# A change to a kernel

A Trainium2 kernel in Tile. Each change is traced through the code before it is run; then its result is given, and at the end why.

## The inputs

From the reference program:

~~~python
D_MODEL = 1024
BATCH = 1
SEQ = 512
DEPTH = 2
N_A = max(1, DEPTH // 2)
N_B = DEPTH - N_A
HGRN_HEADS = 8
HGRN_DK = D_MODEL // HGRN_HEADS
HGRN_DV = D_MODEL // HGRN_HEADS
HGRN_FDIM = HGRN_HEADS * HGRN_DK
HGRN_CHUNK = 16
SB_HEADS = 8
SB_HEAD_DIM = 128
SB_DIM = SB_HEADS * SB_HEAD_DIM
SB_QBLOCK = 128
PEER_HEADS = 4
PEER_NKEYS = 128
PEER_N = PEER_NKEYS * PEER_NKEYS
PEER_DK = 256
PEER_TOPK = 16
PEER_TOKEN_BLOCK = 128
NORM_EPS = 1e-6
DEPTH_2 = 1
H_A = 4
DK_A = 128
DV_A = 128
W_A = H_A * DV_A
CONV_W = 4
CHUNK = 64
H_B = 4
R_KV = 128
DV_B = 128
W_B = H_B * DV_B
H_IDX = 8
D_IDX = 64
TOPK_MAX = 256
Q_BLOCK = 128
N_BUCKETS = 32
MAX_EXACT = 16
MAX_DIST = 128
EPS = 1e-6
SPLITS = (3 * W_A, W_A, H_A, H_A, H_B * R_KV, R_KV, W_B, H_IDX * D_IDX, D_IDX, H_IDX)
SPLIT_OFFSETS = (3072 // 2, 2048, 2052, 2056, 2568, 2696, 3208, 3720, 3784)
D_IN = 3792
_drawn_inputs = setup_inputs
def setup_inputs(seed=0):
    out = dict(first_inputs(seed))
    for name, value in second_inputs(seed + 1).items():
        if name != "x":
            out[name + "_2"] = value
    return out
def setup_inputs(seed=0):
    import zlib
    import numpy as np
    out = dict(_drawn_inputs(seed))
    spreads = {}
    factors = {'norm_mix_g': 5.547,
     'norm_ffn_g': 11.333,
     'hgrn_lb_logits': 3.596,
     'hgrn_onorm_g': 7.281,
     'kv_ada_b': 5.399,
     'kv_norm_g': 7.911,
     'final_norm_g': 2.695,
     'b_ada_2': 4.402,
     'g_gdn_2': 27.914,
     'g_kv_2': 8.0,
     'rel_bias_2': 2.828,
     'g_post_2': 10.834}
    for name, (base, spread) in spreads.items():
        noise = np.random.default_rng([zlib.crc32(name.encode()), seed]).standard_normal(out[name].shape)
        drawn = base * np.exp(spread * noise) if base else spread * noise
        out[name] = __import__('jax').numpy.asarray(drawn.astype(out[name].dtype))
    for name, factor in factors.items():
        out[name] = (out[name] * factor).astype(out[name].dtype)
    return out
~~~

## The kernel

This version passes the check below. Parts that the changes do not touch are left out, as marked.

~~~python
import math
from contextlib import ExitStack
import numpy as np
import concourse.bass as bass
import concourse.tile as tile
from concourse import mybir
from concourse._compat import with_exitstack
F = mybir.dt.float32
BF = mybir.dt.bfloat16
I32 = mybir.dt.int32
U32 = mybir.dt.uint32
AF = mybir.ActivationFunctionType
OP = mybir.AluOpType
AX = mybir.AxisListType
PSUM = bass.MemoryType.PSUM
DRAM = bass.MemoryType.DRAM
D = 1024
KC = 8
NB = 4
EPS = 1e-6
NEG = -1e30
MARK = -3e38
GATHER_BUFS = 8
SPREAD = 1.05
UNITS = {(0, 0): 186, (0, 2): 224, (1, 0): 220, (1, 2): 430}
ADA_PACE = 1
W_BUFS = 4
ARENA = 56 * 256
PE_SLOTS = {(0, 0): 16, (0, 1): 16, (0, 2): 24, (0, 3): 24, (1, 0): 24, (1, 1): 24, (1, 2): 16, (1, 3): 16}
def constants():
    i = np.arange(128)
    r, c = i[:, None], i[None, :]
    f = lambda m: np.asarray(m, np.float32)
    one = np.ones((128, 128), np.float32)
    parts = [
        ("ident", f(r == c)),
        ("anti", f(r + c == 127)),
        ("ones", one),
        ("ntri", -f(r >= c)),
        ("nones", -one),
        ("before", f(r < c)),
    ]
    same = lambda n: (r // n) == (c // n)
    parts.append(("hg0", f(same(16) & (r <= c))))
    for lv, m in enumerate((16, 32, 64)):
        parts.append((f"hg{lv + 1}", f(same(2 * m) & (r % (2 * m) < m) & (c % (2 * m) >= m))))
    parts.append(("tri64", f(same(64) & (r <= c))))
    parts.append(("same64", f(same(64))))
    for lv, m in enumerate((1, 2, 4, 8, 16, 32)):
        parts.append((f"inv{lv}", f(same(2 * m) & (r % (2 * m) < m) & (c % (2 * m) >= m))))
    parts.append(("negm", np.where(c <= r, 0.0, NEG).astype(np.float32)))
    parts.append(("nafter", np.where(r >= c, NEG, 0.0).astype(np.float32)))
    parts.append(("scan", np.tile(f(np.arange(512) % 16 != 0), (128, 1))))
    parts.append(("iota", np.tile(f(np.arange(16)), (128, 1))))
    parts = dict(parts)
    at, cols = {}, 0
    order = ["ident", "ones", "iota", "hg0", "hg1", "hg2", "hg3", "scan", "ntri", "nones", "before", "nafter", "anti", "tri64",
             "same64", "inv0", "inv1", "inv2", "inv3", "inv4", "inv5", "negm"]
    for n in order:
        at[n] = (cols, parts[n].shape[1])
        cols += parts[n].shape[1]
    main = np.ascontiguousarray(np.concatenate([parts[n] for n in order], 1))
    n = np.maximum(np.arange(640) - 127, 0)
    nf = np.maximum(n, 1).astype(np.float32)
    large = 16 + (np.log(nf / np.float32(16)) / np.float32(math.log(8.0)) * np.float32(16)).astype(np.int32)
    bucket = np.where(n < 16, n, np.minimum(large, 31))
    onehot = f(np.arange(32)[:, None] == bucket[None, :])
    return main, at, np.ascontiguousarray(onehot)
def interleave(*gens):
    live = list(gens)
    while live:
        for g in list(live):
            try:
                yield next(g)
            except StopIteration:
                live.remove(g)
def run(g):
    for _ in g:
        pass
@with_exitstack
def kernel_body(ctx: ExitStack, tc: tile.TileContext, a, at, out, dump=None, stop=None):
    nc = tc.nc
    ctx.enter_context(tc.manual_schedule(engines={mybir.EngineType.SP}))
    sb = ctx.enter_context(tc.tile_pool(name="sb", bufs=1))
    ps = ctx.enter_context(tc.tile_pool(name="ps", bufs=1, space=PSUM))
    dr = ctx.enter_context(tc.tile_pool(name="dr", bufs=1, space=DRAM))
    V, A, T, G, SP = nc.vector, nc.scalar, nc.tensor, nc.gpsimd, nc.sync
    def S(name, shape, dt=F, bufs=1, tag=None):
        if dump is not None:
            n = int(np.prod(shape[1:])) * (2 if dt == BF else 4)
            o = dump.get(tag or name, (0, 0))
            dump[tag or name] = (max(o[0], n), max(o[1], bufs))
        return sb.tile(list(shape), dt, name=name, tag=tag or name, bufs=bufs)
    def t2():
        return S("t2", [128, 512], bufs=10)
    def s1(n=1):
        return S("s1", [128, n], bufs=16, tag="s1" if n == 1 else f"s{n}")
    def mmt():
        return ps.tile([128, 512], F, name="mm", bufs=2)
    def axt():
        return ps.tile([128, 512], F, name="ax", bufs=2)
    def pot():
        return ps.tile([128, 512], F, name="po", bufs=2)
    LNEXP, SIGM, GELU = "natural_log_exp_and_others", "sigmoid_and_others", "gelu_and_others"
    SETS = {AF.Exp: LNEXP, AF.Ln: LNEXP, AF.Sigmoid: SIGM, AF.Gelu: GELU}
    table = {"set": None, "load": None, "ops": []}
    after = mybir.DependencyInfo(mybir.DependencyClass.NoSync, mybir.DependencyReason.DATA)
    def act(out_, in_, fn, **kw):
        s = SETS.get(fn)
        if s and table["set"] != s:
            ld = A.preload_act_table_set(s)
            for i in table["ops"]:
                tc.add_manual_dep(ld.ins, i.ins.name, after, reason="table")
            table.update(set=s, load=ld, ops=[])
        i = A.activation(out_, in_, fn, **kw)
        if s:
            tc.add_manual_dep(i.ins, table["load"].ins.name, after, reason="table")
            table["ops"].append(i)
    def mm(o, lhsT, rhs, start=True, stop=True, **kw):
        T.matmul(o, lhsT, rhs, start=start, stop=stop, **kw)
    def tt(o, x, y, op):
        V.tensor_tensor(o, x, y, op=op)
    def ts(o, x, s, op, s2=None, op2=None):
        if op2 is None:
            V.tensor_scalar(o, x, s, None, op0=op)
        else:
            V.tensor_scalar(o, x, s, s2, op0=op, op1=op2)
    def stt(o, x, s, y, op, op2, **kw):
        V.scalar_tensor_tensor(o, x, s, y, op0=op, op1=op2, **kw)
    def four(p):
        return p.rearrange("p (a b) -> p a b", a=4)
    def each(m):
        return m.unsqueeze(1).to_broadcast([128, 4, 128])
    def b3(ap, n):
        return ap.unsqueeze(2).to_broadcast([ap.shape[0], ap.shape[1], n])
    def piece(name, i):
        o, n = at["pieces"][name][i]
        t = S("w", [128, KC, 256], bufs=W_BUFS)[:, :, :n]
        SP.dma_start(t, a[name][o:o + 128 * KC * n].rearrange("(p k n) -> p k n", p=128, k=KC))
        return t
    arena = S("arena", [128, ARENA])
    def AR(kb, *shape, dt=F):
        o, n = int(kb * 256), int(np.prod(shape))
        assert o + n <= ARENA, (kb, shape)
        v = arena[:, o:o + n]
        if dt != F:
            v = v.bitcast(dt)
        if len(shape) == 2:
            v = v.rearrange("p (a b) -> p a b", a=shape[0])
        elif len(shape) == 3:
            v = v.rearrange("p (a b c) -> p a b c", a=shape[0], b=shape[1])
        return v
    C = {}
    def load_constants(names, dst, q):
        c0 = at[names[0]][0]
        c1 = sum(at[names[-1]])
        q.dma_start(dst[:, :c1 - c0], a["cst"][:, c0:c1])
        for n in names:
            o, w = at[n]
            C[n] = dst[:, o - c0:o - c0 + w]
    eps = S("eps", [128, 1])
    one = S("one", [128, 1])
    H = [S(f"h{b}", [128, D]) for b in range(NB)]
# ... lines 164 to 166 left out
    SP.dma_start(cols, a["vec"])
    load_constants(["ident", "ones", "iota"], S("cst", [128, 272]), A)
    ident = C["ident"]
    SP.dma_start(H[0], x_rows[0:128])
    vecs = {n: cols[:, o:o + w] for n, (o, w) in at["vecs"].items()}
    def rms(src, n, scale=None):
        junk = S("junk", [128, D], BF)
        ss = s1()
        act(junk[:, :n], src, AF.Square, accum_out=ss)
        ln = s1()
        act(ln, ss, AF.Ln, scale=1.0 / n, bias=eps)
        r = s1()
        act(r, ln, AF.Exp, scale=-0.5)
        return r
    def norm_T(src, ga, sh, dst, t0):
        r = rms(src, D)
        dg = S("dg", [128, 128], bufs=4)
        ts(dg, ident, r, OP.mult)
        yield
        for half in range(2):
            p = mmt()
            for j in range(4):
                k = 4 * half + j
                mm(p[:, j * 128:(j + 1) * 128], src[:, k * 128:(k + 1) * 128], dg)
            for j in range(4):
                k = 4 * half + j
                act(dst[:, k, t0:t0 + 128], p[:, j * 128:(j + 1) * 128], AF.Identity,
                    scale=ga[:, k:k + 1], bias=sh[:, k:k + 1])
            yield
    def projT(p, w, c0, n, xT, Tn):
        for k in range(KC):
            mm(p[:n, :Tn], w[:, k, c0:c0 + n], xT[:, k, :Tn], k == 0, k == KC - 1)
    def proj(p, w, n, xT, t0):
        for k in range(KC):
            mm(p[:, :n], xT[:, k, t0:t0 + 128], w[:, k, :n], k == 0, k == KC - 1)
    def residual(w, xT, blks, gate):
        ws = [piece(w, q) for q in range(4)]
        for i, b in enumerate(blks):
            for half in range(2):
# ... lines 206 to 213 left out
                yield
    def ada(cact, name, i, bias, dst):
        acc = S("acc", [128, D], bufs=2)
        for k in range(KC):
# ... lines 218 to 228 left out
        yield
    def spread(cols, dst):
        for half in range(2):
            p = axt()
            for j in range(4):
                dg = S("dg", [128, 128], bufs=4)
                ts(dg, ident, cols[:, 4 * half + j:4 * half + j + 1], OP.mult)
                mm(p[:, j * 128:(j + 1) * 128], C["ones"], dg)
            A.copy(dst[:, half * 512:half * 512 + 512], p)
            yield
    mods = {}
    def gain(dst, g, scale):
        stt(dst, scale, 1.0, g, OP.add, OP.mult)
    states = AR(16, 8, 128)
    scm = [AR(20 + 2 * i, 4, 128) for i in range(2)]
    turn = {}
    def rot(name, kb, each, n, *shape):
        i = turn[name] = (turn.get(name, -1) + 1) % n
        return AR(kb + i * each, *shape)
    def hgrn_proj(hp, hT, got):
        w = piece("hgrn_w_in", 8 + hp)
        vn = rot("vn", 24, 2, 2, 2, 256)
# ... lines 251 to 266 left out
        sq, sg = t2(), t2()
# ... lines 268 to 277 left out
    def hgrn_pair(d, blks, og):
# ... lines 279 to 348 left out
        sq, rn = kk, lf
# ... lines 350 to 358 left out
        yield
    def hgrn(blks, hT, og):
        got = []
        yield from hgrn_proj(0, hT, got)
        for hp in range(4):
            now, nxt = got, []
            gens = [hgrn_pair(d, blks, og) for d in now]
            if hp < 3:
                gens.append(hgrn_proj(hp + 1, hT, nxt))
            yield from interleave(*gens)
            got = nxt
    def norm_blocks(blks, ga, sh, dst):
        for i, b in enumerate(blks):
            yield from norm_T(H[b], ga, sh, dst, i * 128)
    skT = {}
    def load_subkeys(l):
        skT[l] = S("skT", [128, 8, 128])
        A.dma_start(skT[l], a["peer_subkeys"][l])
    routed = {}
    def top16(src, w, best, idx):
        V.max(best[:, 0:8], src)
        V.max_index(idx[:, 0:8], best[:, 0:8], src)
        V.match_replace(w, best[:, 0:8], src, MARK)
        V.max(best[:, 8:16], w)
        V.max_index(idx[:, 8:16], best[:, 8:16], w)
    def route_q(l, blks, xTs, qTs):
        ws = [piece("peer_w_q", 4 * l + q) for q in range(4)]
# ... lines 386 to 393 left out
    def natural(xT):
        xn = S("xn", [128, D], bufs=2)
        for half in range(2):
            p = axt()
            for j in range(4):
                T.transpose(p[:, j * 128:(j + 1) * 128], xT[:, 4 * half + j], ident)
            A.copy(xn[:, half * 512:half * 512 + 512], p)
            yield
        return xn
    def route_pick(l, b, qT, xT, kb):
# ... lines 404 to 406 left out
        for half in range(2):
# ... lines 408 to 423 left out
        flat = S("rl", [128, 4, 16], U32)
# ... lines 425 to 448 left out
        idx = S("idx", [128, 64], I32, bufs=2)
        tt(idx, ex, ef[:, 1], OP.add)
        gt = S("gt", [128, 4, 16], bufs=2)
        tt(gt, best, best[:, :, 0:1].to_broadcast([128, 4, 16]), OP.subtract)
        act(gt, gt, AF.Exp)
        yield
        sm = S("rsm", [128, 4])
        V.tensor_reduce(sm, gt, axis=AX.X, op=OP.add)
        V.reciprocal(sm, sm)
        tt(gt, gt, b3(sm, 16), OP.mult)
        routed[l, b] = (idx, gt.rearrange("p a b -> p (a b)"), xn)
        yield
    u_rows = a["peer_u"].rearrange("l n d -> (l n) d")
    v_rows = a["peer_v"].rearrange("l n d -> (l n) d")
    def gather(rows, idx, e):
        t = S("g", [128, D], bufs=GATHER_BUFS)
        G.indirect_dma_start(out=t, out_offset=None, in_=rows,
                             in_offset=bass.IndirectOffsetOnAxis(ap=idx[:, e:e + 1], axis=0))
        return t
    def peer(l, b, g2):
        idx, gt, xn = routed[l, b]
        npe = PE_SLOTS[l, b]
        on_pe = [((e + 1) * npe) // 64 > (e * npe) // 64 for e in range(64)]
        hid = S("hid", [128, 64], bufs=2)
        w = S("pw", [128, 64], bufs=2)
        junk = S("junkd", [128, D], BF)
        for e in range(64):
            t = gather(u_rows, idx, e)
            stt(junk, t, 1.0, xn, OP.mult, OP.mult, accum_out=hid[:, e:e + 1])
            if e % 32 == 31:
                g = slice(e - 31, e + 1)
                act(w[:, g], hid[:, g], AF.Gelu)
                tt(w[:, g], w[:, g], gt[:, g], OP.mult)
            yield
        acc = S("acc", [128, D], bufs=2)
        vp = ps.tile([128, D], F, name="vp", bufs=1) if npe else None
        first_d, first_p, left = True, True, npe
        for e in range(64):
            t = gather(v_rows, idx, e)
            if on_pe[e]:
                dg = S("dgv", [128, 128], bufs=4)
                act(dg, ident, AF.Copy, scale=w[:, e:e + 1])
                left -= 1
                for half in range(2):
                    sl = slice(half * 512, half * 512 + 512)
                    mm(vp[:, sl], dg, t[:, sl], first_p, left == 0)
                first_p = False
            elif first_d:
                ts(acc, t, w[:, e:e + 1], OP.mult)
                first_d = False
            else:
                stt(acc, t, w[:, e:e + 1], acc, OP.mult, OP.add)
            yield
        if npe:
            tt(acc, acc, vp, OP.add)
        tt(acc, acc, g2, OP.mult)
        tt(H[b], H[b], acc, OP.add)
    kT = AR(0, 8, 512)
    vN = AR(16, NB, D)
    def keys_values(blks, hT):
        n = len(blks)
        Tn = 128 * n
        c0 = blks[0] * 128
        for q in range(4):
            w = piece("kv_w", q)
            for jj in range(2):
                p = mmt()
                projT(p, w, jj * 128, 128, hT, Tn)
                A.copy(kT[:, 2 * q + jj, c0:c0 + Tn], p[:, :Tn])
                yield
        for half in range(2):
            ws = [piece("kv_w", 4 + 2 * half + q) for q in range(2)]
            for i, b in enumerate(blks):
                p = mmt()
                for q in range(2):
                    proj(p[:, q * 256:(q + 1) * 256], ws[q], 256, hT, i * 128)
                    yield
                A.copy(vN[:, b, half * 512:half * 512 + 512], p)
                yield
    def queries(blks, hT, qT):
        Tn = 128 * len(blks)
        for q in range(4):
            w = piece("sb_w_q", q)
            for jj in range(2):
                p = mmt()
                projT(p, w, jj * 128, 128, hT, Tn)
                act(qT[:, 2 * q + jj, :Tn], p[:, :Tn], AF.Copy, scale=128 ** -0.5)
                yield
    def stick_head(b, h, q, o):
        n = b + 1
        N = 128 * n
# ... lines 540 to 563 left out
        for j in range(n):
            mm(p[:, :128], vN[:, j, h * 128:(h + 1) * 128], l[:, j * 128:(j + 1) * 128], j == 0, j == n - 1)
        A.copy(o, p[:, :128])
        yield
    def stick(blks, qT, oT):
        for i, b in enumerate(blks):
            for h in range(0, 8, 2):
                c = slice(i * 128, i * 128 + 128)
                yield from interleave(*[stick_head(b, hh, qT[:, hh, c], oT[:, hh, c]) for hh in (h, h + 1)])
    sec = {}
    halo = S("halo", [128, 12, 3])
    gst, ikT, ckn, ckT = AR(0, 4, 128), AR(2, 512), AR(4, NB, 128), AR(6, 512)
    hT2, up, cv = AR(23, KC, 128), AR(27, 12, 131), AR(33.25, 12, 128)
    iqT, qbT, gz, zbs = AR(39.5, 4, 128), AR(41.5, 4, 128), AR(43.5, 4, 128), AR(45.5, 4, 128)
    def flat(t):
        return t.rearrange("p a b -> p (a b)")
    def second_setup():
        for nm, src, n in (("dtb", a["dt_bias_2"][0], 4), ("nea", a["a_log_2"][0], 4), ("gkv", a["g_kv_2"][0], 128)):
            t = S(nm, [128, n])
            A.dma_start(t, src.unsqueeze(0).to_broadcast([128, n]))
            sec[nm] = t
        act(sec["nea"], sec["nea"], AF.Exp)
        ts(sec["nea"], sec["nea"], -1.0, OP.mult)
        load_constants(["tri64", "same64", "inv0", "inv1", "inv2", "inv3", "inv4", "inv5", "negm"], AR(18, 1152), A)
        load_constants(["anti"], AR(24, 128), A)
        sec["wuv"] = AR(16, 4, 128)
        A.dma_start(sec["wuv"], a["w_uv_2"][0].rearrange("h r d -> r h d"))
        t = sec["fg"] = S("fg", [128, D], bufs=2, tag="acc")
        A.dma_start(t, a["final_norm_g"].unsqueeze(0).to_broadcast([128, D]))
        V.memset(gst, 0.0)
        V.memset(halo, 0.0)
        yield
        rel = S("rel", [32, 4])
        A.dma_start(rel, a["rel_bias_2"])
        oh = AR(26, 640)[:32]
        A.dma_start(oh, a["onehot"])
        row = AR(30, 640)[:4]
        for c0, c1 in ((0, 512), (512, 640)):
            p = axt()
            mm(p[:4, :c1 - c0], rel, oh[:, c0:c1])
            A.copy(row[:, c0:c1], p[:4, :c1 - c0])
        yield
        scr = dr.tile([4, 640], F, name="bscr")
        A.dma_start(scr, row)
        R = AR(34, 4, 512)
        for h in range(4):
            A.dma_start(R[:, h], bass.AP(tensor=scr.tensor, offset=scr.offset + h * 640, ap=[[1, 128], [1, 512]]))
        sec["bias"] = AR(8, 4, 512)
        yield
        for h in range(4):
            p = axt()
            for c in range(4):
                mm(p[:, c * 128:(c + 1) * 128], R[:, h, 384 - 128 * c:512 - 128 * c], C["anti"])
            A.copy(sec["bias"][:, h], p)
            yield
    def second_norm(b):
        r = rms(H[b], D)
        stt(H[b], H[b], r, sec["fg"], OP.mult, OP.mult)
        yield
        yield from norm_T(H[b], mods["A2nd"], mods["sh2nd"], hT2, 0)
    def second_index(b, d):
        c = slice(b * 128, b * 128 + 128)
        w = piece("w_in_2", 14)
        p = mmt()
        proj(p, w, 144, hT2, 0)
        nat = d["nat"] = S("nat", [128, 144])
        A.copy(nat, p[:, :144])
        yield
        w = piece("w_in_2", 15)
        p = mmt()
        projT(p, w, 0, 128, hT2, 128)
        A.copy(ikT[:, c], p[:, :128])
        yield
        p = mmt()
        for q in range(2):
            w = piece("w_in_2", 12 + q)
            for jj in range(2):
                j = 2 * q + jj
                projT(p[:, j * 128:(j + 1) * 128], w, jj * 128, 128, hT2, 128)
                yield
        A.copy(flat(iqT), p)
        r = rms(nat[:, 0:128], 128)
        stt(ckn[:, b, :], nat[:, 0:128], r, sec["gkv"], OP.mult, OP.mult)
        yield
        p = axt()
        T.transpose(p[:, :128], ckn[:, b, :], ident)
        A.copy(ckT[:, c], p[:, :128])
        yield
    def second_rest(b, d):
        for j in range(0, 12, 2):
            w = piece("w_in_2", j // 2)
            p = mmt()
            for jj in range(2):
                projT(p[:, jj * 128:(jj + 1) * 128], w, jj * 128, 128, hT2, 128)
                yield
            A.copy(up[:, j:j + 2, 3:131], p[:, :256].rearrange("p (a b) -> p a b", a=2))
            if j == 0:
                V.tensor_copy(up[:, :, 0:3], halo)
            for jj in range(2):
                cw = vecs["conv"]
                ts(cv[:, j + jj], up[:, j + jj, 0:128], cw[:, j + jj:j + jj + 1], OP.mult)
                for tap in range(1, 4):
                    i = 12 * tap + j + jj
                    stt(cv[:, j + jj], up[:, j + jj, tap:tap + 128], cw[:, i:i + 1], cv[:, j + jj], OP.mult, OP.add)
                yield
        V.tensor_copy(halo, up[:, :, 128:131])
        for dst, at_ in ((qbT, 8), (gz, 6), (zbs, 10)):
            p = mmt()
            for q in range(2):
                w = piece("w_in_2", at_ + q)
                for jj in range(2):
                    j = 2 * q + jj
                    projT(p[:, j * 128:(j + 1) * 128], w, jj * 128, 128, hT2, 128)
                    yield
            if dst is qbT:
                A.copy(flat(dst), p)
                sg = t2()
                act(sg[:, :4], d["nat"][:, 128:132], AF.Sigmoid)
                d["beta"] = S("beta", [128, 4])
                V.tensor_copy(d["beta"], sg[:, :4])
                for j in range(0, 12, 4):
                    x = cv[:, j:j + 4]
                    sg = t2()
                    act(sg, flat(x), AF.Sigmoid)
                    tt(flat(x), flat(x), sg, OP.mult)
            else:
                sg = t2()
                act(sg, p, AF.Sigmoid)
                if dst is gz:
                    stt(flat(gz), p, vecs["g_gdn"], sg, OP.mult, OP.mult)
                else:
                    tt(flat(zbs), p, sg, OP.mult)
            yield
    def dsa_choose(b, d):
        N = 128 * (b + 1)
        iw = S("iw", [128, 8])
        ts(iw, d["nat"][:, 136:144], 8 ** -0.5 * 64 ** -0.5, OP.mult)
        sc = t2()
        for h in range(8):
            p = axt()
            r = slice(64 * (h % 2), 64 * (h % 2) + 64)
            mm(p[:, :N], iqT[r, h // 2, :], ikT[r, :N])
            rl = t2()
            act(rl[:, :N], p[:, :N], AF.Relu)
            if h:
                stt(sc[:, :N], rl[:, :N], iw[:, h:h + 1], sc[:, :N], OP.mult, OP.add)
            else:
                ts(sc[:, :N], rl[:, :N], iw[:, 0:1], OP.mult)
            yield
        if b == 0:
            d["mask"] = C["negm"]
            return
        tt(sc[:, N - 128:N], sc[:, N - 128:N], C["negm"], OP.add)
        for i in range(16):
            m8 = s1(8)
            V.max(m8, sc[:, :N])
            V.match_replace(sc[:, :N], m8, sc[:, :N], MARK)
            yield
        ts(sc[:, :N], sc[:, :N], MARK, OP.not_equal, NEG, OP.mult)
        d["mask"] = sc[:, :N]
        yield
    def dsa_attend(b, d):
        N = 128 * (b + 1)
        for h in range(4):
            p = pot()
            mm(p[:, :N], qbT[:, h], ckT[:, :N])
            l = t2()
            m, s = s1(), s1()
            stt(l[:, :N], p[:, :N], 128 ** -0.5, sec["bias"][:, h, 512 - N:], OP.mult, OP.add)
            yield
            V.tensor_tensor_reduce(out=l[:, :N], in0=l[:, :N], in1=d["mask"], op0=OP.add, op1=OP.max, scale=1.0,
                                   scalar=MARK, accum_out=m)
            ts(m, m, -1.0, OP.mult)
            yield
            act(l[:, :N], l[:, :N], AF.Exp, bias=m, accum_out=s)
            yield
            V.reciprocal(s, s)
            dg = S("dg", [128, 128], bufs=4)
            ts(dg, ident, s, OP.mult)
            yield
            p = pot()
            for j in range(b + 1):
                mm(p[:, j * 128:(j + 1) * 128], l[:, j * 128:(j + 1) * 128], dg)
            pT = t2()
            A.copy(pT[:, :N], p[:, :N])
            yield
            p = axt()
            for j in range(b + 1):
                mm(p[:, :128], ckn[:, j], pT[:, j * 128:(j + 1) * 128], j == 0, j == b)
            o = S("kn", [128, 128], bufs=2)
            A.copy(o, p[:, :128])
            yield
            mm(p[:, 128:256], sec["wuv"][:, h], o)
            tt(hT2[:, 4 + h], p[:, 128:256], zbs[:, h], OP.mult)
            yield
    def gdn(b, d):
        LT, aT, kg, dT = (AR(47.5 + 2 * i, 4, 128) for i in range(4))
        kbg, vb, wT = (AR(27 + 2 * i, 4, 128) for i in range(3))
        q, k, v = cv[:, 0:4], cv[:, 4:8], cv[:, 8:12]
        bt = d["beta"]
        for x in (q, k):
            sq = t2()
            act(sq, flat(x), AF.Square)
            p = axt()
            mm(p, C["ones"], sq)
            yield
            act(sq, p, AF.Ln, bias=eps)
            act(sq, sq, AF.Exp, scale=-0.5)
            yield
            if x is q:
                stt(flat(x), flat(x), 128 ** -0.5, sq, OP.mult, OP.mult)
            else:
                tt(flat(x), flat(x), sq, OP.mult)
        g4 = S("g4", [128, 24])
        x4, l4, g, col = g4[:, 0:4], g4[:, 4:8], g4[:, 8:12], g4[:, 12:20]
        tt(x4, d["nat"][:, 132:136], sec["dtb"], OP.add)
        act(l4, x4, AF.Abs)
        act(l4, l4, AF.Exp, scale=-1.0)
        act(l4, l4, AF.Ln, bias=one)
        stt(g, x4, 0.0, l4, OP.max, OP.add)
        tt(g, g, sec["nea"], OP.mult)
        yield
# ... lines 786 to 801 left out
        eg = t2()
        act(eg, gcr, AF.Exp)
        for h in range(4):
            ts(dT[:, h], four(gcr)[:, h], gc[:, h:h + 1], OP.subtract, 0.0, OP.min)
        yield
        act(flat(dT), flat(dT), AF.Exp)
        p = pot()
        for h in range(4):
            mm(four(p)[:, h], k[:, h], q[:, h])
        yield
        tt(dT, dT, each(C["tri64"]), OP.mult)
        tt(flat(aT), p, flat(dT), OP.mult)
        tt(flat(q), flat(q), eg, OP.mult)
        db = t2()
        tt(four(db), each(ident), b3(bt, 128), OP.mult)
        yield
        pb, p = pot(), pot()
        mm(pb, C["ones"], db)
        for h in range(4):
            mm(four(p)[:, h], k[:, h], k[:, h])
        yield
        tt(flat(dT), pb, flat(dT), OP.mult)
        tt(flat(LT), p, flat(dT), OP.mult)
        yield
        p = axt()
# ... lines 827 to 837 left out
        for lv in range(6):
# ... lines 839 to 851 left out
            Y = four(t2())
# ... lines 853 to 867 left out
        act(flat(wT), p, AF.Copy, scale=-1.0)
# ... lines 869 to 871 left out
        for c in range(2):
# ... lines 873 to 882 left out
            if b < NB - 1 or c == 0:
# ... lines 884 to 887 left out
                for h in range(4):
                    stt(gst[:, h], gst[:, h], four(eg)[:, h, 64 * c + 63:64 * c + 64], four(p)[:, h], OP.mult, OP.add)
            yield
        sq = t2()
        act(sq, po, AF.Square)
        p = axt()
        mm(p, C["ones"], sq)
        yield
        act(sq, p, AF.Ln, scale=1.0 / 128, bias=eps)
        act(sq, sq, AF.Exp, scale=-0.5)
        yield
        tt(sq, po, sq, OP.mult)
        tt(flat(hT2[:, 0:4]), sq, flat(gz), OP.mult)
        yield
    def second_out(b):
        pp, ss = [], s1(2)
        for half in range(2):
            p = mmt()
            for q in range(2):
                w = piece("w_out_2", 2 * half + q)
                proj(p[:, q * 256:(q + 1) * 256], w, 256, hT2, 0)
                yield
            junk = S("junk", [128, D], BF)
            act(junk[:, :512], p, AF.Square, accum_out=ss[:, half:half + 1])
            pp.append(p)
        r = s1()
        tt(r, ss[:, 0:1], ss[:, 1:2], OP.add)
        act(r, r, AF.Ln, scale=1.0 / D, bias=eps)
        act(r, r, AF.Exp, scale=-0.5)
        yield
        for half in range(2):
            sl = slice(half * 512, half * 512 + 512)
            tmp = t2()
            stt(tmp, pp[half], r, mods["gcolrow"][:, sl], OP.mult, OP.mult)
            tt(H[b][:, sl], H[b][:, sl], tmp, OP.add)
            A.dma_start(out_rows[b * 128:(b + 1) * 128, sl], H[b][:, sl])
            yield
    def second(b):
        d = {}
        yield from second_norm(b)
        yield from second_index(b, d)
        yield from interleave(dsa_choose(b, d), second_rest(b, d))
        yield from interleave(gdn(b, d), dsa_attend(b, d))
        yield from second_out(b)
    V.memset(eps, EPS)
    V.memset(one, 1.0)
    for t in scm:
        V.memset(t, 0.0)
    for b in range(1, NB):
        A.dma_start(H[b], x_rows[b * 128:(b + 1) * 128])
    load_constants(["hg0", "hg1", "hg2", "hg3", "scan"], AR(40, 1024), A)
    load_subkeys(0)
    cacts = {}
# ... lines 941 to 969 left out
    def ada_other(w, i, cact, bias, name):
        cols = S("m" + name, [128, 8])
        yield from ada(cact, w, i, bias[:, 8 * i:8 * i + 8], cols)
        mods[name] = cols
    def ada_rest():
# ... lines 975 to 983 left out
        mods["ada"] = True
    def row(tag, name):
        t = S(tag, [128, D], bufs=1)
        yield from spread(mods[name], t)
        mods[name + "row"] = t
    def hgrn_stage(blks):
        hT, og = AR(0, KC, 256), AR(8, KC, 256)
        yield from norm_blocks(blks, mods["A10"], mods["sh10"], hT)
        yield from hgrn(blks, hT, og)
    def hgrn_end(blks):
        yield from residual("hgrn_w_out", AR(8, KC, 256), blks, mods["g10row"])
    def queries_of(l, blks, kx, kq):
        xTs = {b: AR(kx + 4 * i, KC, 128) for i, b in enumerate(blks)}
        qTs = {b: AR(kq + 4 * i, KC, 128) for i, b in enumerate(blks)}
        yield from route_q(l, blks, xTs, qTs)
    def pick(l, b, kq, kx, kb):
        i = b % 2
        yield from route_pick(l, b, AR(kq + 4 * i, KC, 128), AR(kx + 4 * i, KC, 128), kb)
    def stick_stage(blks):
        hT, qT = AR(32, KC, 256), AR(40, KC, 256)
        yield from norm_blocks(blks, mods["Akv"], mods["shkv"], hT)
        yield from keys_values(blks, hT)
        yield from norm_blocks(blks, mods["A11"], mods["sh11"], hT)
        yield from queries(blks, hT, qT)
        yield from stick(blks, qT, qT)
        yield from residual("sb_w_out", qT, blks, mods["g11row"])
    def stick_setup():
        load_constants(["ntri", "nones", "before", "nafter"], AR(48, 512), A)
        yield
    def subkeys(l):
        load_subkeys(l)
        yield
    def chain(*makes):
        for m in makes:
            yield from m()
    def merge(main, side, total):
        n = 256
        count = done = 0
        for _ in main:
            done += 1
            want = min(done * SPREAD / n, 1.0) * total
            while side and count < want:
                if next(side, side) is side:
                    side = None
                else:
                    count += 1
        for _ in side or ():
            count += 1
        return count
    def dumpH():
        for b in range(NB):
            SP.dma_start(out_rows[b * 128:(b + 1) * 128], H[b])
    def prologue(rest):
        def until(name):
            while name not in mods:
                next(rest)
        yield from hgrn_stage([0, 1])
# ... lines 1041 to 1052 left out
    for _ in prologue(rest):
        steps += 1
        for _ in range(int(steps * ADA_PACE) - int((steps - 1) * ADA_PACE)):
            next(rest, None)
    if stop == "h0":
        for _ in rest:
            pass
        return dumpH()
    run(rest)
    units = {"prologue": steps}
    beside = {
        (0, 0): [lambda: hgrn_stage([2, 3]), lambda: hgrn_end([2, 3]), lambda: queries_of(0, [2, 3], 0, 8),
                 lambda: pick(0, 2, 8, 0, 44), lambda: pick(0, 3, 8, 0, 44)],
        (0, 2): [stick_setup, lambda: row("g1row", "g11"), lambda: stick_stage([0, 1]), lambda: subkeys(1),
                 lambda: queries_of(1, [0, 1], 32, 40), lambda: pick(1, 0, 40, 32, 50), lambda: pick(1, 1, 40, 32, 50)],
        (1, 0): [lambda: stick_stage([2, 3]), lambda: queries_of(1, [2, 3], 32, 40),
                 lambda: pick(1, 2, 40, 32, 50), lambda: pick(1, 3, 40, 32, 50)],
        (1, 2): [second_setup, lambda: row("g1row", "gcol"), lambda: second(0), lambda: second(1), lambda: second(2)],
    }
    for l in range(2):
        for b in (0, 2):
            if b == 0 and l == 1:
                run(row("g2row", "g21"))
            g2 = mods[f"g2{l}row"]
            main = chain(lambda: peer(l, b, g2), lambda: peer(l, b + 1, g2))
            units[l, b] = merge(main, chain(*beside[l, b]), UNITS[l, b])
            if stop == f"p{l}{b}":
                return dumpH()
    run(second(3))
    if dump is not None:
        dump["units"] = units
PIECES = {n: [(c, c + 256) for c in range(0, w, 256)] for n, w in (
    ("hgrn_w_in", 4096), ("hgrn_w_out", D), ("kv_w", 2 * D), ("sb_w_q", D), ("sb_w_out", D), ("peer_w_q", D),
    ("w_out_2", D))}
PIECES["w_in_2"] = [(c, c + 256) for c in (0, 256, 512, 768, 1024, 1280, 1536, 1792, 2056, 2312, 2696, 2952, 3208, 3464)]
PIECES["w_in_2"] += [(2568, 2696, 2048, 2056, 3784, 3792), (3720, 3784, 3720, 3784)]
def lay(inputs):
    v = {n: np.asarray(x) for n, x in inputs.items()}
    at = {"pieces": {}, "vecs": {}}
    for n, cuts in PIECES.items():
        parts, o = [], 0
# ... lines 1094 to 1118 left out
def build(nc, inputs, **kw):
    v, at = lay(inputs)
    arrays = {}
    args = {}
    for name, x in v.items():
        x = arrays[f"in_{name}_dram"] = np.ascontiguousarray(x)
        args[name] = nc.dram_tensor(f"in_{name}_dram", x.shape, mybir.dt.from_np(x.dtype), kind="ExternalInput").ap()
    out = nc.dram_tensor("out_0_dram", (1, 512, D), F, kind="ExternalOutput").ap()
    with tile.TileContext(nc, schedule_with_timeline_sim=True) as tc:
        kernel_body(tc, args, at, out, **kw)
    return arrays
def kernel(**inputs):
    import concourse.bacc as bacc
    from concourse.bass_utils import run_bass_kernel_spmd
    nc = bacc.Bacc("TRN2", target_bir_lowering=False, num_devices=1)
    arrays = build(nc, inputs)
    r = run_bass_kernel_spmd(nc, [arrays], core_ids=[0])
    return r.results[0]["out_0_dram"]
~~~

## The check

Each version is built for the chip and then run in the instruction-level simulator with its race detector on. The run must end, and the outputs must be finite and agree with the reference within bounds. A version can fail by a data race, a semaphore race, a deadlock, NaN or inf, wrong values, a read of memory that it has not written, or a refusal by the build. The simulator fills memory that was never written with NaN and refuses most reads of bytes that still belong to an earlier tile. Tile gives a tile its slot at its first write; tiles of one tag take their slots in the order in which the code first writes them, while other ready work may be reordered; a deadlock over slots is found when the kernel is built.

## Change 1, to the kernel above

~~~diff
--- before.py
+++ after.py
@@ -22,10 +22,11 @@
 MARK = -3e38
 GATHER_BUFS = 8
 SPREAD = 1.05
-UNITS = {(0, 0): 186, (0, 2): 224, (1, 0): 220, (1, 2): 430}
-ADA_PACE = 1
+UNITS = {(0, 0): 186, (0, 2): 224, (1, 0): 220, (1, 2): 382}
+PACE = {(0, 0): 1.05, (0, 2): 1.05, (1, 0): 1.05, (1, 2): 1.2}
+ADA_PACE = 1.0
 W_BUFS = 4
-ARENA = 56 * 256
+ARENA = 15488
 PE_SLOTS = {(0, 0): 16, (0, 1): 16, (0, 2): 24, (0, 3): 24, (1, 0): 24, (1, 1): 24, (1, 2): 16, (1, 3): 16}
 def constants():
     i = np.arange(128)
@@ -170,7 +171,7 @@
     SP.dma_start(H[0], x_rows[0:128])
     vecs = {n: cols[:, o:o + w] for n, (o, w) in at["vecs"].items()}
     def rms(src, n, scale=None):
-        junk = S("junk", [128, D], BF)
+        junk = t2().bitcast(BF)
         ss = s1()
         act(junk[:, :n], src, AF.Square, accum_out=ss)
         ln = s1()
@@ -573,8 +574,9 @@
     sec = {}
     halo = S("halo", [128, 12, 3])
     gst, ikT, ckn, ckT = AR(0, 4, 128), AR(2, 512), AR(4, NB, 128), AR(6, 512)
-    hT2, up, cv = AR(23, KC, 128), AR(27, 12, 131), AR(33.25, 12, 128)
-    iqT, qbT, gz, zbs = AR(39.5, 4, 128), AR(41.5, 4, 128), AR(43.5, 4, 128), AR(45.5, 4, 128)
+    def chain(*makes):
+        for m in makes:
+            yield from m()
     def flat(t):
         return t.rearrange("p a b -> p (a b)")
     def second_setup():
@@ -585,7 +587,7 @@
         act(sec["nea"], sec["nea"], AF.Exp)
         ts(sec["nea"], sec["nea"], -1.0, OP.mult)
         load_constants(["tri64", "same64", "inv0", "inv1", "inv2", "inv3", "inv4", "inv5", "negm"], AR(18, 1152), A)
-        load_constants(["anti"], AR(24, 128), A)
+        load_constants(["anti"], AR(23, 128), A)
         sec["wuv"] = AR(16, 4, 128)
         A.dma_start(sec["wuv"], a["w_uv_2"][0].rearrange("h r d -> r h d"))
         t = sec["fg"] = S("fg", [128, D], bufs=2, tag="acc")
@@ -616,85 +618,86 @@
                 mm(p[:, c * 128:(c + 1) * 128], R[:, h, 384 - 128 * c:512 - 128 * c], C["anti"])
             A.copy(sec["bias"][:, h], p)
             yield
-    def second_norm(b):
+    def second_norm(b, t0, hT):
         r = rms(H[b], D)
         stt(H[b], H[b], r, sec["fg"], OP.mult, OP.mult)
         yield
-        yield from norm_T(H[b], mods["A2nd"], mods["sh2nd"], hT2, 0)
-    def second_index(b, d):
-        c = slice(b * 128, b * 128 + 128)
-        w = piece("w_in_2", 14)
-        p = mmt()
-        proj(p, w, 144, hT2, 0)
-        nat = d["nat"] = S("nat", [128, 144])
-        A.copy(nat, p[:, :144])
-        yield
-        w = piece("w_in_2", 15)
-        p = mmt()
-        projT(p, w, 0, 128, hT2, 128)
-        A.copy(ikT[:, c], p[:, :128])
-        yield
-        p = mmt()
-        for q in range(2):
-            w = piece("w_in_2", 12 + q)
-            for jj in range(2):
-                j = 2 * q + jj
-                projT(p[:, j * 128:(j + 1) * 128], w, jj * 128, 128, hT2, 128)
-                yield
-        A.copy(flat(iqT), p)
-        r = rms(nat[:, 0:128], 128)
-        stt(ckn[:, b, :], nat[:, 0:128], r, sec["gkv"], OP.mult, OP.mult)
-        yield
-        p = axt()
-        T.transpose(p[:, :128], ckn[:, b, :], ident)
-        A.copy(ckT[:, c], p[:, :128])
-        yield
-    def second_rest(b, d):
+        yield from norm_T(H[b], mods["A2nd"], mods["sh2nd"], hT, t0)
+    def by_heads(hT, Tn, first):
+        m = min(512 // Tn, 4)
+        p = None
+        for j in range(4):
+            if j % 2 == 0:
+                w = piece("w_in_2", first + j // 2)
+            if j % m == 0:
+                p = mmt()
+            projT(p[:, j % m * Tn:(j % m + 1) * Tn], w, j % 2 * 128, 128, hT, Tn)
+            yield (slice(j + 1 - m, j + 1), p[:, :m * Tn]) if (j + 1) % m == 0 else None
+    def second_conv(Tn, hT, cv):
         for j in range(0, 12, 2):
             w = piece("w_in_2", j // 2)
             p = mmt()
             for jj in range(2):
-                projT(p[:, jj * 128:(jj + 1) * 128], w, jj * 128, 128, hT2, 128)
-                yield
-            A.copy(up[:, j:j + 2, 3:131], p[:, :256].rearrange("p (a b) -> p a b", a=2))
-            if j == 0:
-                V.tensor_copy(up[:, :, 0:3], halo)
+                projT(p[:, jj * Tn:(jj + 1) * Tn], w, jj * 128, 128, hT, Tn)
+                yield
+            up = rot("up", 50.375, 2.0625, 2, 2, 3 + Tn)
+            A.copy(up[:, :, 0:3], halo[:, j:j + 2])
+            A.copy(up[:, :, 3:3 + Tn], p[:, :2 * Tn].rearrange("p (a b) -> p a b", a=2))
+            A.copy(halo[:, j:j + 2], up[:, :, Tn:Tn + 3])
             for jj in range(2):
                 cw = vecs["conv"]
-                ts(cv[:, j + jj], up[:, j + jj, 0:128], cw[:, j + jj:j + jj + 1], OP.mult)
+                ts(cv[:, j + jj], up[:, jj, 0:Tn], cw[:, j + jj:j + jj + 1], OP.mult)
                 for tap in range(1, 4):
                     i = 12 * tap + j + jj
-                    stt(cv[:, j + jj], up[:, j + jj, tap:tap + 128], cw[:, i:i + 1], cv[:, j + jj], OP.mult, OP.add)
-                yield
-        V.tensor_copy(halo, up[:, :, 128:131])
-        for dst, at_ in ((qbT, 8), (gz, 6), (zbs, 10)):
-            p = mmt()
-            for q in range(2):
-                w = piece("w_in_2", at_ + q)
-                for jj in range(2):
-                    j = 2 * q + jj
-                    projT(p[:, j * 128:(j + 1) * 128], w, jj * 128, 128, hT2, 128)
-                    yield
-            if dst is qbT:
-                A.copy(flat(dst), p)
-                sg = t2()
-                act(sg[:, :4], d["nat"][:, 128:132], AF.Sigmoid)
-                d["beta"] = S("beta", [128, 4])
-                V.tensor_copy(d["beta"], sg[:, :4])
-                for j in range(0, 12, 4):
-                    x = cv[:, j:j + 4]
+                    stt(cv[:, j + jj], up[:, jj, tap:tap + Tn], cw[:, i:i + 1], cv[:, j + jj], OP.mult, OP.add)
+                yield
+    def second_silu(Tn, cv, ds):
+        for d in ds:
+            d["beta"] = S("beta", [128, 4], bufs=2)
+            act(d["beta"], d["nat"][:, 128:132], AF.Sigmoid)
+        for j in range(0, 12, 512 // Tn):
+            x = flat(cv[:, j:j + 512 // Tn])
+            sg = t2()
+            act(sg, x, AF.Sigmoid)
+            tt(x, x, sg, OP.mult)
+        yield
+    def second_small(b, t0, hT, d):
+        p = mmt()
+        proj(p, d["w"], 144, hT, t0)
+        nat = d["nat"] = S("nat", [128, 144], bufs=2)
+        A.copy(nat, p[:, :144])
+        yield
+    def second_shared(b, d):
+        nat = d["nat"]
+        r = rms(nat[:, 0:128], 128)
+        stt(ckn[:, b, :], nat[:, 0:128], r, sec["gkv"], OP.mult, OP.mult)
+        yield
+        p = axt()
+        T.transpose(p[:, :128], ckn[:, b, :], ident)
+        A.copy(ckT[:, b * 128:b * 128 + 128], p[:, :128])
+        yield
+    def second_index(c0, Tn, hT, iqT):
+        w = piece("w_in_2", 15)
+        p = mmt()
+        projT(p, w, 0, 128, hT, Tn)
+        A.copy(ikT[:, c0:c0 + Tn], p[:, :Tn])
+        yield
+        for r in by_heads(hT, Tn, 12):
+            if r:
+                A.copy(flat(iqT[:, r[0]]), r[1])
+            yield
+    def second_gates(Tn, hT, gz, zbs):
+        for dst, at_ in ((gz, 6), (zbs, 10)):
+            for r in by_heads(hT, Tn, at_):
+                if r:
                     sg = t2()
-                    act(sg, flat(x), AF.Sigmoid)
-                    tt(flat(x), flat(x), sg, OP.mult)
-            else:
-                sg = t2()
-                act(sg, p, AF.Sigmoid)
-                if dst is gz:
-                    stt(flat(gz), p, vecs["g_gdn"], sg, OP.mult, OP.mult)
-                else:
-                    tt(flat(zbs), p, sg, OP.mult)
-            yield
-    def dsa_choose(b, d):
+                    act(sg[:, :r[1].shape[1]], r[1], AF.Sigmoid)
+                    if dst is gz:
+                        stt(flat(gz[:, r[0]]), r[1], vecs["g_gdn"], sg[:, :r[1].shape[1]], OP.mult, OP.mult)
+                    else:
+                        tt(flat(zbs[:, r[0]]), r[1], sg[:, :r[1].shape[1]], OP.mult)
+                yield
+    def dsa_choose(b, d, iqT):
         N = 128 * (b + 1)
         iw = S("iw", [128, 8])
         ts(iw, d["nat"][:, 136:144], 8 ** -0.5 * 64 ** -0.5, OP.mult)
@@ -722,7 +725,7 @@
         ts(sc[:, :N], sc[:, :N], MARK, OP.not_equal, NEG, OP.mult)
         d["mask"] = sc[:, :N]
         yield
-    def dsa_attend(b, d):
+    def dsa_attend(b, d, qbT, zbs, mix):
         N = 128 * (b + 1)
         for h in range(4):
             p = pot()
@@ -754,16 +757,18 @@
             A.copy(o, p[:, :128])
             yield
             mm(p[:, 128:256], sec["wuv"][:, h], o)
-            tt(hT2[:, 4 + h], p[:, 128:256], zbs[:, h], OP.mult)
-            yield
-    def gdn(b, d):
-        LT, aT, kg, dT = (AR(47.5 + 2 * i, 4, 128) for i in range(4))
-        kbg, vb, wT = (AR(27 + 2 * i, 4, 128) for i in range(3))
+            tt(mix[:, 4 + h], p[:, 128:256], zbs[:, h], OP.mult)
+            yield
+    def gdn(b, d, cv, gz, mix):
+        LT, aT, dT = (AR(54.5 + 2 * i, 4, 128) for i in range(3))
+        more = S("skT", [128, 8, 128])
+        kg, vb = more[:, 0:4], more[:, 4:8]
+        kbg, wT = dT, LT
         q, k, v = cv[:, 0:4], cv[:, 4:8], cv[:, 8:12]
         bt = d["beta"]
         for x in (q, k):
             sq = t2()
-            act(sq, flat(x), AF.Square)
+            act(four(sq), x, AF.Square)
             p = axt()
             mm(p, C["ones"], sq)
             yield
@@ -771,9 +776,9 @@
             act(sq, sq, AF.Exp, scale=-0.5)
             yield
             if x is q:
-                stt(flat(x), flat(x), 128 ** -0.5, sq, OP.mult, OP.mult)
+                stt(x, x, 128 ** -0.5, four(sq), OP.mult, OP.mult)
             else:
-                tt(flat(x), flat(x), sq, OP.mult)
+                tt(x, x, four(sq), OP.mult)
         g4 = S("g4", [128, 24])
         x4, l4, g, col = g4[:, 0:4], g4[:, 4:8], g4[:, 8:12], g4[:, 12:20]
         tt(x4, d["nat"][:, 132:136], sec["dtb"], OP.add)
@@ -811,7 +816,7 @@
         yield
         tt(dT, dT, each(C["tri64"]), OP.mult)
         tt(flat(aT), p, flat(dT), OP.mult)
-        tt(flat(q), flat(q), eg, OP.mult)
+        tt(q, q, four(eg), OP.mult)
         db = t2()
         tt(four(db), each(ident), b3(bt, 128), OP.mult)
         yield
@@ -897,17 +902,16 @@
         act(sq, sq, AF.Exp, scale=-0.5)
         yield
         tt(sq, po, sq, OP.mult)
-        tt(flat(hT2[:, 0:4]), sq, flat(gz), OP.mult)
-        yield
-    def second_out(b):
+        tt(mix[:, 0:4], four(sq), gz, OP.mult)
+        yield
+    def second_out(b, t0, mix, ws):
         pp, ss = [], s1(2)
         for half in range(2):
             p = mmt()
             for q in range(2):
-                w = piece("w_out_2", 2 * half + q)
-                proj(p[:, q * 256:(q + 1) * 256], w, 256, hT2, 0)
-                yield
-            junk = S("junk", [128, D], BF)
+                proj(p[:, q * 256:(q + 1) * 256], ws[2 * half + q], 256, mix, t0)
+                yield
+            junk = t2().bitcast(BF)
             act(junk[:, :512], p, AF.Square, accum_out=ss[:, half:half + 1])
             pp.append(p)
         r = s1()
@@ -922,13 +926,56 @@
             tt(H[b][:, sl], H[b][:, sl], tmp, OP.add)
             A.dma_start(out_rows[b * 128:(b + 1) * 128, sl], H[b][:, sl])
             yield
-    def second(b):
-        d = {}
-        yield from second_norm(b)
-        yield from second_index(b, d)
-        yield from interleave(dsa_choose(b, d), second_rest(b, d))
-        yield from interleave(gdn(b, d), dsa_attend(b, d))
-        yield from second_out(b)
+    def second(blks):
+        n = len(blks)
+        Tn = 128 * n
+        hT, mix = AR(22.5, KC, Tn), AR(22.5 if n == 2 else 26.5, KC, Tn)
+        cv, qbT, gz, zbs = AR(30.5, 12, Tn), AR(42.5, 4, Tn), AR(46.5, 4, Tn), AR(50.5, 4, Tn)
+        iqT = AR(54.5 if n == 2 else 36.5, 4, Tn)
+        ds = [{} for _ in blks]
+        t0s = [128 * i for i in range(n)]
+        each_ = list(zip(blks, t0s, ds))
+        def of(t, t0):
+            return t[:, :, t0:t0 + 128]
+        def small():
+            for b, t0, d in each_:
+                yield from second_norm(b, t0, hT)
+            w = piece("w_in_2", 14)
+            for b, t0, d in each_:
+                d["w"] = w
+                yield from second_small(b, t0, hT, d)
+        def index():
+            yield from second_index(blks[0] * 128, Tn, hT, iqT)
+            for b, t0, d in each_:
+                yield from second_shared(b, d)
+        def conv():
+            yield from second_conv(Tn, hT, cv)
+            yield from second_silu(Tn, cv, ds)
+        def others():
+            for r in by_heads(hT, Tn, 8):
+                if r:
+                    A.copy(flat(qbT[:, r[0]]), r[1])
+                yield
+            yield from second_gates(Tn, hT, gz, zbs)
+        def delta():
+            for b, t0, d in each_:
+                yield from gdn(b, d, of(cv, t0), of(gz, t0), of(mix, t0))
+        def attend():
+            for b, t0, d in each_:
+                yield from dsa_attend(b, d, of(qbT, t0), of(zbs, t0), of(mix, t0))
+        def choose():
+            yield from interleave(*[dsa_choose(b, d, of(iqT, t0)) for b, t0, d in each_])
+        yield from small()
+        if n == 2:
+            yield from index()
+            yield from interleave(choose(), chain(conv, others))
+            yield from interleave(delta(), attend())
+        else:
+            yield from conv()
+            yield from interleave(delta(), chain(index, choose, others, attend))
+        ws = [piece("w_out_2", q) for q in range(4)]
+        for b, t0, _ in each_:
+            yield from second_out(b, t0, mix, ws)
     V.memset(eps, EPS)
     V.memset(one, 1.0)
     for t in scm:
@@ -1013,15 +1060,12 @@
     def subkeys(l):
         load_subkeys(l)
         yield
-    def chain(*makes):
-        for m in makes:
-            yield from m()
-    def merge(main, side, total):
+    def merge(main, side, total, pace):
         n = 256
         count = done = 0
         for _ in main:
             done += 1
-            want = min(done * SPREAD / n, 1.0) * total
+            want = min(done * pace / n, 1.0) * total
             while side and count < want:
                 if next(side, side) is side:
                     side = None
@@ -1067,7 +1111,7 @@
                  lambda: queries_of(1, [0, 1], 32, 40), lambda: pick(1, 0, 40, 32, 50), lambda: pick(1, 1, 40, 32, 50)],
         (1, 0): [lambda: stick_stage([2, 3]), lambda: queries_of(1, [2, 3], 32, 40),
                  lambda: pick(1, 2, 40, 32, 50), lambda: pick(1, 3, 40, 32, 50)],
-        (1, 2): [second_setup, lambda: row("g1row", "gcol"), lambda: second(0), lambda: second(1), lambda: second(2)],
+        (1, 2): [second_setup, lambda: row("g1row", "gcol"), lambda: second([0, 1]), lambda: second([2])],
     }
     for l in range(2):
         for b in (0, 2):
@@ -1075,10 +1119,10 @@
                 run(row("g2row", "g21"))
             g2 = mods[f"g2{l}row"]
             main = chain(lambda: peer(l, b, g2), lambda: peer(l, b + 1, g2))
-            units[l, b] = merge(main, chain(*beside[l, b]), UNITS[l, b])
+            units[l, b] = merge(main, chain(*beside[l, b]), UNITS[l, b], PACE[l, b])
             if stop == f"p{l}{b}":
                 return dumpH()
-    run(second(3))
+    run(second([3]))
     if dump is not None:
         dump["units"] = units
 PIECES = {n: [(c, c + 256) for c in range(0, w, 256)] for n, w in (
~~~

### Trace

1. Hunks in order.
- Constants: UNITS[1,2] goes 430 to 382; PACE is new; ARENA goes 14336 to 15488 floats.
- `rms`: junk becomes a bitcast `t2` tile (10 slots).
- The views hT2, up, cv, iqT, qbT, gz and zbs are removed; `chain` moves up; `anti` moves to 23 KiB.
- `second_norm`, `by_heads`, `second_conv`, `second_silu`, `second_small`, `second_shared`, `second_index` and `second_gates` replace the old projections; `nat` and `beta` get bufs=2; `up` rotates at 50.375.
- `dsa_choose` and `dsa_attend` take views; their bodies are otherwise kept, `iw` included.
- `gdn`: LT, aT and dT sit at 54.5, 56.5 and 58.5; kg and vb move to a tile of tag `skT`; kbg=dT, wT=LT.
- `second_out`: weights are passed in, junk is from `t2`.
- `second(blks)`: one or two blocks, with new interleavings.
- `merge` gets a pace; the side lists use `second([0, 1])`, `second([2])`, and at the end `second([3])`.

2. Arena growth. 1152 floats are 4608 B more per partition. The tag `junk` (2048 B) goes away, `nat` adds 576 B and `beta` 16 B. Net growth is 3152 B before padding. Some tags sit in lines left out, so no total can be formed.

3. `rms` junk. `t2().bitcast(BF)` gives 1024 bf16 elements, and `junk[:, :n]` has n at most D=1024. It fits, and the tile is dead after the Square.

4. Views for n=2. hT and mix 22.5 to 30.5, cv 30.5 to 42.5, qbT to 46.5, gz to 50.5, zbs to 54.5, iqT 54.5 to 58.5. The `up` slots start at 50.375, each 528 floats, with 2*259=518 used; they end at 54.5. They overlap gz and zbs, but `chain(conv, others)` writes gz and zbs after the last `up` read in code order, and Tile orders accesses to the one arena tile. LT and aT over iqT come after `choose()` has finished in code. dT ends at 60.5 KiB = 15488 floats, exactly ARENA.

5. Constants in the arena. tri64 to negm occupy 18 to 22.5 KiB (1152 floats). `anti` at 23 is overwritten by hT only after setup has used it. This closes on the order setup, row, second.

6. Conv halo. For each j pair, `halo[:, j:j + 2]` is copied into `up`, then overwritten from `up[:, :, Tn:Tn + 3]`. Columns Tn to Tn+2 are the last three inputs. `V.memset(halo, 0.0)` fills it first. Correct for Tn=256 and 128.

7. `by_heads`. Tn=256: m=2, so p is taken at j=0 and 2, and results come at j=1 and 3 with slices 0:2 and 2:4. Tn=128: m=4, result at j=3 with slice 0:4. The p width is 512 in both, one bank. The value is consumed before the next `mmt()`.

8. Single-slot tags under the new concurrency. `choose()` for n=2 is `interleave(*[dsa_choose(b, d, ...)])` over blocks 0 and 1. Does each temporary tolerate two live instances? `nat` and `beta` were widened. But `iw = S("iw", [128, 8])` keeps the default bufs=1. By hand:
- Round 1, block 0: `ts(iw, ...)` writes iw0; head 0 writes rl (t2), then `ts(sc...)` reads iw0 and first-writes sc0 (t2).
- Round 1, block 1: `ts(iw, ...)` is the first write of iw1 and needs the slot of iw0. Head 0 writes its rl, then `ts(sc...)` reads iw1 and first-writes sc1 (t2).
- Rounds 2 to 8, block 0: heads 1 to 7 each write a new rl (t2), and `stt(..., iw[:, h:h + 1], ...)` reads iw0, last at h=7.

9. Can the scheduler run block 0's heads first and so free iw0? Each of those heads needs a fresh `rl` of tag `t2`. Tiles of one tag are first written in code order, so block 0's rl of head 1 is first written after sc1. sc1 is first written by the `ts` that reads iw1. iw1 waits for iw0's release, which waits for block 0's head 7 `stt`, which waits for its rl, which comes behind sc1. The chain closes on itself: iw1, iw0 release, rl of head 7, sc1, iw1. The ten slots of `t2` do not help, since order and not space holds the rl back. Reordering on VectorE cannot break it either.

10. Order of gz for n=1. `interleave(delta(), chain(index, choose, others, attend))`: is gz written before gdn reads it? The chain's yields for b=2: index 5, shared 2, choose 25, q heads 4, then gz in the fourth of its own steps, round 40. gdn has yields in lines left out. The old 430 equals 9 (setup 7, row 2) + 3*86 + 58 + 3G, giving G=35. The new 382 equals 9 + 159 + 109 + 3G, giving G=35 again. gdn's `tt(mix[:, 0:4], four(sq), gz, OP.mult)` then stands in round 35, before round 40. It would multiply by a gz left by blocks 0 and 1: finite, wrong values. This fault lies behind step 9 and rests on the constants for G.

11. Remaining places. `second_out` holds four `w` pieces with W_BUFS=4, and no further piece is asked for before the first is released. `more` of tag `skT` follows the last routing use of layer 1's subkeys, and the gdn calls of two blocks are sequential. kbg=dT is written, and wT=LT is read, in lines left out, so their lifetimes are not judged. The `act(d["beta"], ...)` write is to SBUF, legal for ScalarE.

12. Weighing. The cycle of step 9 uses only printed lines and holds on every schedule, and it is met at the build. The stale gz of step 10 would come only in a run. Forecast: the build should find a deadlock over the single slot of `iw` against the order of `t2` in `second([0, 1])`.

Verdict before the run: it deadlocks (chance of passing: 3 in 100).

### Result

The version deadlocked.

~~~text
DeadlockException: Deadlock detected!
Tile iw_10430 (needed by I-10431, InstTensorScalarPtr from kernel.py::126) is waiting for a slot of tag 'iw' (without tag= or offset=, a tile's tag is its name) of pool 'sb' (bufs=1); all of that tag's slots are held by iw_10406.
Tile g4_11714 (needed by I-11715, InstTensorTensor from kernel.py::123) is waiting for a slot of tag 'g4' (without tag= or offset=, a tile's tag is its name) of pool 'sb' (bufs=1); all of that tag's slots are held by g4_11124.
Tile ax_10487 (needed by I-10488, InstMatmult from kernel.py::121) is waiting for a slot of tag 'ax' (without tag= or offset=, a tile's tag is its name) of pool 'ps' (bufs=2); all of that tag's slots are held by ax_10451, ax_10468.
Tile mm_11019 (needed by I-11020, InstMatmult from kernel.py::121) is waiting for a slot of tag 'mm' (without tag= or offset=, a tile's tag is its name) of pool 'ps' (bufs=2); all of that tag's slots are held by mm_10948, mm_10986.
Tile w_12172 (needed by I-12173, InstDMACopy from kernel.py::140) is waiting for a slot of tag 'w' (without tag= or offset=, a tile's tag is its name) of pool 'sb' (bufs=4); all of that tag's slots are held by w_11017, w_11044, w_12168, w_12170.
Tile g_11801 (needed by I-11804, InstDMACopy from kernel.py::466) is waiting for a slot of tag 'g' (without tag= or offset=, a tile's tag is its name) of pool 'sb' (bufs=8); all of that tag's slots are held by g_11687, g_11698, g_11708, g_11726, g_11745, g_11756, g_11769, g_11786.
If the tiles on a line above must be live at the same time, raise bufs= for their tag or give some of them another tag.
  line 1178, in kernel: arrays = build(nc, inputs)
  line 1171, in build: with tile.TileContext(nc, schedule_with_timeline_sim=True) as tc:
~~~

## Trying a fix

Steps 8 and 9 found it: `iw_10430`, block 1's, waits for the slot that `iw_10406`, block 0's, holds. The repair is to give `iw` two slots. Step 10's stale `gz` in the one-block branch lies behind it, so `others` must come before `delta()`.

~~~diff
--- before.py
+++ after.py
@@ -700,5 +700,5 @@
     def dsa_choose(b, d, iqT):
         N = 128 * (b + 1)
-        iw = S("iw", [128, 8])
+        iw = S("iw", [128, 8], bufs=2)
         ts(iw, d["nat"][:, 136:144], 8 ** -0.5 * 64 ** -0.5, OP.mult)
         sc = t2()
@@ -972,6 +972,6 @@
             yield from interleave(delta(), attend())
         else:
-            yield from conv()
-            yield from interleave(delta(), chain(index, choose, others, attend))
+            yield from chain(conv, others)
+            yield from interleave(delta(), chain(index, choose, attend))
         ws = [piece("w_out_2", q) for q in range(4)]
         for b, t0, _ in each_:
~~~

Both blocks can now hold an `iw`, so `sc` of block 1 no longer waits for block 0's last head. The second slot costs 32 B per partition before padding. `gz` is written before any `gdn` read, with the unit totals unchanged. `attend` now starts near round 33 and meets only the tail of `gdn`. The aliases `kbg = dT` and `wT = LT`, and the peak use of `t2`, rest on left-out lines and remain the main risk. Chance of passing: 77 in 100.

The patched version passed the check.

The pass confirms the patch as a whole, in the simulator and not on a chip. Two `iw` slots cure the fault. The second hunk adds more order than needed and was not proven alone: "`others` must come before `delta()`" is too strong, since `chain(others, index, choose, attend)` would write `gz` in round 8. It gives up the overlap of `others` with `gdn`. G=35 and "only the tail of `gdn`" rest on left-out yields.

## Why change 1 failed

The deciding rule is Tile's slot rule: a live tile keeps its slot until its last use, and the first writes of one tag follow code order. The order of first writes is among the rules given with the check, and the messages show the held slot. The same `iw` line stood in the passing kernel, protected there by one `dsa_choose` per `second(b)`, with `b` run one after another.

On a chip. The build stops while the instructions are being ordered, so no program exists and nothing reaches a chip.

The trace in hindsight. The forecast was right. Steps 8 and 9 decided it, and both hold.

Recounted: step 2 gives 4608 - 2048 + 576 + 16 = 3152 B before padding. Step 10 gives 9 + 258 + 58 + 105 = 430 and 9 + 159 + 109 + 105 = 382, so G=35, and `gz` is written in round 40.

Step 10 rested on left-out `gdn` yields inferred from UNITS. Its stale `gz` was never shown, since no version with two `iw` slots and the old order was run. The patched version rules it out by running `others` before `delta()` starts. Step 11 left the lifetimes of `kbg` and `wT` open; the patched version keeps both aliases and passed, so they broke nothing that the check compares.

To carry over. When a change interleaves two instances of a generator that used to run alone, list every tile that stays live across its yields and compare it with `bufs`. Then follow the shared tags' first-write order, which can close a cycle even while a tag still has free slots.
